# A change to a kernel

A Trainium2 kernel in raw Bass. Each change is traced through the code before it is run; then its result is given, and at the end why.

## The inputs

From the reference program:

~~~python
D_MODEL = 2048
BATCH = 1
SEQ = 256
DEPTH = 1
CHUNK = 64
D_MIX = D_MODEL
NORM_EPS = 1e-6
DSA_WIDTH = D_MIX // 2
DSA_HEAD_DIM = 128
DSA_HEADS = DSA_WIDTH // DSA_HEAD_DIM
IDX_HEADS = 16
IDX_DIM = 64
TOPK_MAX = 256
ROPE_THETA = 10000.0
RWKV_WIDTH = D_MIX - DSA_WIDTH
RWKV_HEAD_DIM = 64
RWKV_HEADS = RWKV_WIDTH // RWKV_HEAD_DIM
DECAY_LORA = 64
AICL_LORA = 64
GATE_LORA = 160
GN_EPS = 64e-5
N_GROUPS = 4
EXPERTS_PER_GROUP = 4
N_EXPERTS = N_GROUPS * EXPERTS_PER_GROUP
TOP_K_IN_GROUP = 2
D_EXPERT = 512
DSA_SPLITS = (DSA_WIDTH, DSA_WIDTH, DSA_WIDTH, IDX_HEADS * IDX_DIM, IDX_DIM, IDX_HEADS)
RWKV_SPLITS = (RWKV_WIDTH, DECAY_LORA, RWKV_WIDTH, RWKV_WIDTH, AICL_LORA, GATE_LORA)
DSA_COLS = sum(DSA_SPLITS)
RWKV_COLS = sum(RWKV_SPLITS)
IN_COLS = DSA_COLS + RWKV_COLS
A_HEADS = 8
A_EXPAND = 128
A_HEAD_V = 128
A_WIDTH = A_HEADS * A_EXPAND
A_CHUNK = 16
B_GROUPS = ((128, 1), (512, 4), (2048, 16))
B_HEADS_PER_GROUP = 4
B_HEAD_DIM = 64
C_WIDTH = 768
def setup_inputs(seed=0):
    out = dict(first_inputs(seed))
    for name, value in second_inputs(seed + 1).items():
        if name != "x":
            out[name + "_2"] = value
    return out
def setup_inputs(seed=0):
    import zlib
    import numpy as np
    out = dict(_drawn_inputs(seed))
    spreads = {}
    factors = {'q_gain': 7.277,
     'k_gain': 8.0,
     'k_k': 22.336,
     'k_a': 3.0,
     'ln_x_w': 6.824,
     'ln_x_b': 26.91,
     'b_route_group': 8.0,
     'b_route_expert': 29.315,
     'rel_bias_2': 49.662,
     'mix_norm_pre_2': 5.194,
     'mix_norm_post_2': 86.251,
     'b_gate_2': 37.926,
     'hgrn_norm_w_2': 53.989,
     'conv_b_2': 64.0,
     'conv_ln_g_2': 200.0,
     'conv_ln_b_2': 200.0,
     'mlp_norm_pre_2': 21.656,
     'mlp_norm_post_2': 88.651,
     'g_ffn': 4.797}
    for name, (base, spread) in spreads.items():
        noise = np.random.default_rng([zlib.crc32(name.encode()), seed]).standard_normal(out[name].shape)
        drawn = base * np.exp(spread * noise) if base else spread * noise
        out[name] = __import__('jax').numpy.asarray(drawn.astype(out[name].dtype))
    for name, factor in factors.items():
        out[name] = (out[name] * factor).astype(out[name].dtype)
    return out
~~~

## The kernel

This version passes the check below. Parts that the changes do not touch are left out, as marked.

~~~python
from contextlib import ExitStack
import numpy as np
import concourse.bass as bass
from concourse import mybir
F32 = mybir.dt.float32
F32R = mybir.dt.float32r
U32 = mybir.dt.uint32
ALU = mybir.AluOpType
ACT = mybir.ActivationFunctionType
AX = mybir.AxisListType
P = 128
D = 2048
S = 256
T = S // P
KT = D // P
# ... lines 16 to 18 left out
HD, NH = 128, 8
IH, ID = 16, 64
AW = NH * HD
# ... lines 22 to 29 left out
NG, EPG = 4, 4
NE = NG * EPG
FE = 512
SLICES = 16
GH, GK = 8, 128
GW = GH * GK
BH, BD = 12, 64
BGH = 4
BW = BH * BD
CW, CK = 768, 31
CT = CW // P
# ... lines 41 to 64 left out
        block = u // (2 * h) == w // (2 * h)
# ... lines 66 to 75 left out
    half = width // 2
# ... lines 77 to 103 left out
def over(ap, axis, n):
    a = ap.unsqueeze(axis)
    shape = list(a.shape)
    shape[axis] = n
    return a.broadcast_to(shape)
class Steps:
    def __init__(self, engine, sem):
        self.engine, self.sem, self.n = engine, sem, 0
    def __call__(self, ins):
        self.n += 1
        ins.then_inc(self.sem, 1)
        self.engine.wait_ge(self.sem, self.n)
        return ins
class Ring:
    def __init__(self, nc, sem, buf):
        self.buf = buf
        self.full = [sem(f"slot{i}_full") for i in range(RING)]
        self.free = [sem(f"slot{i}_free") for i in range(RING)]
        self.loads = self.uses = 0
    def load(self, sp, slot, src, k, cols=NB):
# ... lines 124 to 151 left out
    def __init__(self, stage, ring, act, body, plain=0, ready=None):
        self.ring, self.act, self.body, self.nc = ring, act, body, stage.chip.nc
        self.plain, self.count, self.ready = plain, body - plain, ready is not None
        self.w = [stage.sb(f"w_{n}", [P, 4, self.HALF, NB], F32R) for n in ("hi", "lo")]
        self.a = ready if self.ready else [stage.sb(f"a_{n}", [P, KT, S], F32R) for n in ("hi", "lo")]
        self.hi_done, self.lo_done, self.half_used, self.act_hi, self.act_lo = (
            stage.sem(n) for n in ("hi_done", "lo_done", "half_used", "act_hi", "act_lo"))
# ... lines 159 to 161 left out
    def begin_scalar(self, sc, cols=lambda j: NB):
# ... lines 163 to 167 left out
    def begin_vector(self, ve, cols=lambda j: NB):
# ... lines 169 to 177 left out
    def chunks(self, make, engine, i, first, last, cols=lambda j: NB):
# ... lines 179 to 184 left out
    def hi(self, sc, j, i, cols=NB):
        ring = self.ring
        sc.wait_ge(ring.full[j % RING], i * (16 * (self.body // RING)) + 16 * (ring.uses + j // RING + 1))
        for half in range(2):
# ... lines 189 to 195 left out
    def lo(self, ve, j, i, cols=NB):
        for half in range(2):
# ... lines 198 to 201 left out
    def use(self, pe, j, i, out, parts, k0, first, last, cols=NB, tiles=T):
        if not self.ready:
            pe.wait_ge(self.act_lo, k0 // KC + 1)
        for half in range(2):
# ... lines 206 to 222 left out
def inverse_root(nc, step, x, y, tmp, asked, rooted):
    step.engine.sem_inc(asked, 1)
    step.engine.wait_ge(rooted, 1)
    step(nc.vector.reciprocal(y, y))
    step(nc.vector.tensor_tensor(tmp, y, y, ALU.mult))
    step(nc.vector.tensor_tensor(tmp, tmp, x, ALU.mult))
    step(nc.vector.tensor_scalar(tmp, tmp, -0.5, 1.5, ALU.mult, ALU.add))
    step(nc.vector.tensor_tensor(y, y, tmp, ALU.mult))
def root(nc, x, y, asked, rooted):
    nc.scalar.wait_ge(asked, 1)
    nc.scalar.activation(y, x, ACT.Sqrt).then_inc(rooted, 1)
class Chip:
    def __init__(self, nc, ctx, dram):
        self.nc, self.dram = nc, dram
        self.psum = ctx.enter_context(nc.psum_tensor("psum", [P, 8, 512], F32))
        self.const = ctx.enter_context(nc.sbuf_tensor("const", [P, MAIN], F32))
        self.ring = Ring(nc, lambda n: ctx.enter_context(nc.semaphore(n)),
                         ctx.enter_context(nc.sbuf_tensor("ring", [P, RING, KC, NB], F32)))
        self.cols = ctx.enter_context(nc.sbuf_tensor("cols", [P, P], F32))
    def c(self, name):
        at, n = COL[name]
        return self.const[:, at:at + n]
class Stage:
    def __init__(self, chip, name):
        self.chip, self.name, self.ctx, self.sems = chip, name, ExitStack(), []
# ... lines 248 to 255 left out
    def sb(self, name, shape, dt=F32):
        return self.ctx.enter_context(self.chip.nc.sbuf_tensor(f"{self.name}_{name}", shape, dt))
    def sem(self, name):
        self.sems.append(self.chip.nc.alloc_semaphore(f"{self.name}_{name}"))
        return self.sems[-1]
    def steps(self, engine, name):
        return Steps(engine, self.sem(name))
CC = {}
# ... lines 264 to 266 left out
    CC[_k] = (_n, _r)
# ... lines 268 to 273 left out
        loaded, rows_in, turned, cleared, zeroed = (
            st.sem(n) for n in ("loaded", "rows_in", "turned", "cleared", "zeroed"))
# ... lines 276 to 289 left out
            def _(pe):
                for slot in range(RING):
                    pe.sem_inc(ring.free[slot], 1)
                pe.wait_ge(loaded, 16)
                pe.wait_ge(rows_in, 16 * len(CC))
                nc.tensor.transpose(chip.psum[:, 0, 0:NPAR], rows[0:NPAR, :],
                                    chip.c("ident")[0:NPAR, 0:NPAR]).then_inc(turned, 1)
            @block.vector
            def _(ve):
                nc.vector.memset(zero[:], 0.0).then_inc(cleared, 1)
                ve.wait_ge(turned, 1)
                nc.vector.tensor_copy(chip.cols[:, 0:NPAR], chip.psum[:, 0, 0:NPAR]).then_inc(cleared, 1)
            @block.scalar
            def _(sc):
                at, n = CC["c_2"]
                sc.wait_ge(cleared, 2)
                nc.scalar.activation(chip.cols[:, at:at + n], chip.psum[:, 0, at:at + n], ACT.Silu)
def normed(chip, name, x, out, gain, shift=None):
    nc = chip.nc
    with Stage(chip, name) as st:
        y, mean, scale = st.sb("y", [P, T, D]), st.sb("mean", [P, T]), st.sb("scale", [P, T])
        tmp = st.sb("tmp", [P, T])
        summed, dve, asked, rooted, scaled, turned, left, left2 = (
            st.sem(n) for n in ("summed", "dve", "asked", "rooted", "scaled", "turned", "left", "left2"))
# ... lines 314 to 353 left out
def project(chip, name, act, weights, width, dst, first_row, next_weights, modulate=False):
# ... lines 355 to 359 left out
    cols = lambda j: width if j % kinds == 0 else NB
# ... lines 361 to 374 left out
            def _(sp):
                ring.rest(sp, weights, iters, body)
                ring.first(sp, next_weights)
# ... lines 378 to 427 left out
                def copy(b, i):
                    ring.done(ve, (b + 1) * block_ - 1, i, body)
                    ve.wait_ge(stored[b], i * (16 * kinds) + 16 * kinds)
                    nc.vector.tensor_copy(out[:, b], chip.psum[:, b * T:(b + 1) * T, 0:width]).then_inc(copied[b], 1)
                    if modulate:
                        nc.vector.tensor_copy(mod_rows[:, b], chip.psum[0:2, per * T + b]).then_inc(copied[b], 1)
# ... lines 434 to 455 left out
            tmp = sb("tmp", [P, T, AW])
# ... lines 457 to 459 left out
            cs, csi = sb("cs", [P, 2, T, HD // 2]), sb("csi", [P, 2, T, ID // 2])
            ss = sb("ss", [P, 2, T, NH])
            rs, rt = sb("rs", [P, 2, T, NH]), sb("rt", [P, 2, T, NH])
# ... lines 463 to 561 left out
            acc = sb("acc", [P, T, S])
# ... lines 563 to 711 left out
    nc, d, bank = chip.nc, chip.dram, chip.psum
# ... lines 713 to 720 left out
    half = lambda i: slice(H * i, H * i + H)
# ... lines 722 to 741 left out
        tmp = y
# ... lines 743 to 962 left out
                        mm = nc.tensor.transpose(bank[0:n, j, t * P:(t + 1) * P], cur[:, t, at:at + n], chip.c("ident"))
# ... lines 964 to 1144 left out
        sq, v = kk, tall(v)
        lnr = part(4).rearrange("p (j n) -> p j n", j=2)
        rows_in, dve, asked, rooted, ready, turned, left = (
            st.sem(n) for n in ("rows_in4", "dve4", "asked4", "rooted4", "ready4", "turned4", "left4"))
        with nc.Block() as block:
            @block.sync
            def _(sp):
                sp.dma_start(lnr[:, 0], row(d["ln_x_w"])).then_inc(rows_in, 16)
                sp.dma_start(lnr[:, 1], row(d["ln_x_b"])).then_inc(rows_in, 16)
# ... lines 1154 to 1172 left out
            def _(pe):
                pe.wait_ge(ready, 1)
                for g in range(4):
                    for q in range(4):
                        kt, t = 2 * g + q // T, q % T
                        mm = nc.tensor.transpose(bank[:, g, q * P:(q + 1) * P], sq[:, t, kt * P:(kt + 1) * P], chip.c("ident"))
                    mm.then_inc(turned, 1)
            @block.scalar
            def _(sc):
                root(nc, stat[:], norm[:], asked, rooted)
                for g in range(4):
                    sc.wait_ge(turned, g + 1)
                    nc.scalar.copy(mixT[:, NH + 2 * g:NH + 2 * g + 2], bank[:, g].rearrange("p (k s) -> p k s", k=2)).then_inc(left, 1)
def square_product(chip, st, act, weights, next_weights, load, begin, leave):
    ring, bank = chip.ring, chip.psum
    body = KT // KC * (D // NB)
    left = st.sem("left")
# ... lines 1190 to 1193 left out
        def _(sp):
            load(sp)
            ring.rest(sp, weights, 1, body)
            if next_weights is not None:
                ring.first(sp, next_weights)
# ... lines 1199 to 1208 left out
        def _(sc):
            split.begin_scalar(sc)
            split.chunks(split.hi, sc, 0, 2, body)
        @block.vector
        def _(ve):
            split.begin_vector(ve)
            begin(ve)
            for b in range(D // NB):
                split.chunks(split.lo, ve, 0, b * KC + 2, min(b * KC + KC + 2, body))
                ring.done(ve, b * KC + KC - 1, 0, body)
                leave(slice(b * NB, (b + 1) * NB), bank[:, pair(b)]).then_inc(left, 1)
# ... lines 1220 to 1231 left out
    nc, bank = chip.nc, chip.psum
    with Stage(chip, name) as st:
        mean, scale, tmp = st.sb("mean", [P, T]), st.sb("scale", [P, T]), st.sb("tmp", [P, T])
        summed, dve, asked, rooted, scaled, turned, hi_made, lo_made = (
            st.sem(n) for n in ("summed", "dve", "asked", "rooted", "scaled", "turned", "hi_made", "lo_made"))
# ... lines 1237 to 1275 left out
    def __init__(self, ctx, nc):
        sb = lambda n, s, dt=F32: ctx.enter_context(nc.sbuf_tensor(f"rt_{n}", s, dt))
        self.parts = [sb(f"a_{n}", [P, KT, S], F32R) for n in ("hi", "lo")]
        self.slot_parts = [sb(f"s_{n}", [P, KT, SLOTS], F32R) for n in ("hi", "lo")]
        self.order = sb("order", [P, NG], mybir.dt.int32)
        self.share, self.slot_share = sb("share", [P, T, EPG]), sb("slot_share", [P, NG, EPG])
def route(chip, y, rt, back, gain):
    nc, d, bank = chip.nc, chip.dram, chip.psum
    N = NG + NE
# ... lines 1285 to 1289 left out
        lg, gmax, gsum, gp = (st.sb(n, s) for n, s in (("lg", [P, T, N]), ("gmax", [P, T]), ("gsum", [P, T]),
                                                        ("gp", [P, T, NG])))
# ... lines 1292 to 1294 left out
        tmp = st.sb("tmp", [P, T, NG, EPG])
# ... lines 1296 to 1310 left out
            def _(sp):
                sp.dma_start(w[:, :, 0:NG], d["w_route_group"][0].rearrange("(k p) n -> p k n", p=P)).then_inc(w_in, 16)
                sp.dma_start(w[:, :, NG:], d["w_route_expert"][0].rearrange("(k p) n -> p k n", p=P)).then_inc(w_in, 16)
                sp.dma_start(b[:, 0:NG], row(d["b_route_group"])).then_inc(b_in, 16)
                sp.dma_start(b[:, NG:], row(d["b_route_expert"])).then_inc(b_in, 16)
                sp.dma_start(masks[:], d["consts"][:, RT0:NCONST]).then_inc(masks_in, 16)
# ... lines 1317 to 1332 left out
                    nc.tensor.matmul(bank[:, 2, 0:NG], chip.c("ones"), pick[:, t], start=(t == 0), stop=(t == T - 1))
                nc.tensor.matmul(bank[:, 2, NG:2 * NG], mask("rt_ahead"), pick[:, 0], start=True, stop=True)
                nc.tensor.matmul(bank[:, 2, 2 * NG:3 * NG], chip.c("ones"), pick[:, 0], start=True, stop=False)
# ... lines 1336 to 1453 left out
ROUNDS = ((1, 0), (1, 1), (1, 2), (0, 0), (1, 3), (2, 0), (2, 1), (0, 1),
          (2, 2), (2, 3), (3, 0), (0, 2), (3, 1), (3, 2), (3, 3), (0, 3))
def experts(chip, x1, rt, back, he, sums, source, next_weights):
    nc, ring, bank = chip.nc, chip.ring, chip.psum
    n_up, one = 8, 12
    last = len(ROUNDS) - 1
# ... lines 1460 to 1466 left out
    with Stage(chip, "moe") as st:
        split = Split(st, ring, None, body, ready=rt.parts)
        heT = [st.sb(f"heT_{n}", [P, KC, S], F32R) for n in ("hi", "lo")]
        act_done, he_done, turned, heT_hi, heT_lo, added, placed, returned = (
            st.sem(n) for n in ("act_done", "he_done", "turned", "heT_hi", "heT_lo", "added", "placed", "returned"))
# ... lines 1472 to 1479 left out
        with nc.Block() as block:
# ... lines 1481 to 1569 left out
            def _(ve):
# ... lines 1571 to 1590 left out
                def add(s, b, j):
                    n, cols = rows(s), slice(b * NB, (b + 1) * NB)
                    ring.done(ve, j, 0, body)
                    if rank(s) == 0:
                        ins = nc.vector.tensor_tensor(x1[:, :, cols], x1[:, :, cols], bank[:, low(s, b):low(s, b) + 2],
                                                      ALU.add)
                    elif ROUNDS[s][1] == 0:
                        ins = nc.vector.tensor_copy(sums[0:n, cols], bank[0:n, low(s, b)])
                    else:
                        ve.wait_ge(added, 4 * s)
                        ins = nc.vector.tensor_tensor(sums[0:n, cols], sums[0:n, cols], bank[0:n, low(s, b)], ALU.add)
# ... lines 1602 to 1625 left out
def feed_forward(chip, act, out, weights, per):
    nc, ring, bank = chip.nc, chip.ring, chip.psum
    n_up = 4
    one = n_up + KC
    body, last = one * per, SLICES - 1
    rounds, left = divmod(last, per)
    pair = lambda b: 4 if b % 2 == 0 else 6
    base = lambda e: n_up + e * one
    at = lambda i, e, step, first: i * (per * step) + (e * step + first)
    with Stage(chip, "mlp") as st:
# ... lines 1636 to 1638 left out
        act_done, he_done, turned, heT_hi, heT_lo, added = (
            st.sem(n) for n in ("act_done", "he_done", "turned", "heT_hi", "heT_lo", "added"))
# ... lines 1641 to 1647 left out
        with nc.Block() as block:
            @block.sync
            def _(sp):
                ring.rest(sp, weights, SLICES // per, body)
# ... lines 1652 to 1671 left out
                def step(i, e):
                    up(i, base(e))
                    down(i, e, base(e) + n_up)
                    pe.wait_ge(added, at(i, e, 4, 4))
                    turn_he(i, e)
# ... lines 1677 to 1682 left out
            def _(sc):
# ... lines 1684 to 1688 left out
                def turned_hi(i, e):
                    sc.wait_ge(turned, at(i, e, 1, 1))
                    for k in range(2):
                        ins = nc.scalar.copy(heT[0][:, 2 * k:2 * k + 2], bank[:, 4 + k].rearrange("p (k s) -> p k s", k=2))
                    ins.then_inc(heT_hi, 1)
                def step(i, e):
                    turned_hi(i, e)
                    hi(i, base(e), 2, 6)
                    f(i, e, base(e) + 3)
                    hi(i, base(e), 6, one + 2)
# ... lines 1699 to 1706 left out
            def _(ve):
# ... lines 1708 to 1711 left out
                def turned_lo(i, e):
                    ve.wait_ge(heT_hi, at(i, e, 1, 1))
                    for k in range(2):
                        ks = slice(2 * k, 2 * k + 2)
                        ins = nc.vector.tensor_tensor(heT[1][:, ks], bank[:, 4 + k].rearrange("p (k s) -> p k s", k=2),
# ... lines 1717 to 1724 left out
                def step(i, e):
                    turned_lo(i, e)
                    lo(i, base(e), 2, n_up + 2)
                    f(i, e)
                    for b in range(4):
                        lo(i, base(e), n_up + 2 + b, n_up + 3 + b)
                        add(i, e, b, base(e) + n_up + b)
                ve.sem_inc(added, 1)
                ve.sem_inc(he_done, 1)
# ... lines 1734 to 1743 left out
def turn(nc, pe, bank, ident, src, turned):
    for q, x in enumerate(src):
        mm = nc.tensor.transpose(bank[:, q * P:(q + 1) * P], x, ident)
    mm.then_inc(turned, 1)
def modulation_columns(chip, modc):
    nc, d = chip.nc, chip.dram
    n = 6 * KT
    with Stage(chip, "modc") as st:
        rows, lo, bias = (st.sb(x, [n, P]) for x in ("rows", "lo", "bias"))
        loaded, dve, ready, turned = (st.sem(x) for x in ("loaded", "dve", "ready", "turned"))
        with nc.Block() as block:
            @block.sync
            def _(sp):
                for a, x in enumerate((rows, lo)):
                    sp.dma_start(x[:], d["mod"][a:a + 1].rearrange("a (r p) -> (a r) p", p=P)).then_inc(loaded, 16)
                sp.dma_start(bias[:], d["b_ada_2"].rearrange("a (r p) -> (a r) p", p=P)).then_inc(loaded, 16)
            @block.vector
            def _(ve):
# ... lines 1762 to 1765 left out
                ve.sem_inc(ready, 1)
                ve.wait_ge(turned, 1)
                step(nc.vector.tensor_copy(modc[:], chip.psum[:, 0, 0:n]))
                for part, name in ((1, "mix_norm_pre_2"), (4, "mlp_norm_pre_2")):
                    g = modc[:, part * KT:(part + 1) * KT]
                    at = CC[name][0]
                    step(nc.vector.scalar_tensor_tensor(g, g, 1.0, chip.cols[:, at:at + KT], ALU.add, ALU.mult))
            @block.tensor
# ... lines 1774 to 1780 stand in the diff
    with Stage(chip, "hg") as st:
# ... lines 1782 to 1788 stand in the diff
        stat, rs, nt = (st.sb(n, [P, T, GH]) for n in ("stat", "rs", "nt"))
        mask = lambda n: masks[:, COL[n][0] - HG0:COL[n][0] - HG0 + P]
        (qz_in, rest_in, dve, act, asked_e, silu, turned, left, ready, sent, exps, scaled, made, taken, asked, rooted,
         out_made, done, turned2, left2) = (
            st.sem(n) for n in ("qz_in", "rest_in", "dve", "act", "asked_e", "silu", "turned", "left", "ready", "sent",
# ... lines 1794 to 1799 left out
        sq = kh[:].rearrange("p g s -> p (g s)").rearrange("p (t n) -> p t n", t=T)
        turns = [([af[:, t, g * P:(g + 1) * P] for g in (2 * i, 2 * i + 1) for t in range(T)], z[:, 2 * i:2 * i + 2])
                 for i in range(GH // 2)]
        turns += [([aq[:, t, g * P:(g + 1) * P] for g in (2 * i, 2 * i + 1) for t in range(T)], qT[:, 2 * i:2 * i + 2])
                  for i in range(GH // 2)]
        def halves(a, h):
            b = a[:].rearrange("p g (n b) -> p (g n) b", b=2 * h)
            return b[:, :, 0:h], b[:, :, h:2 * h]
# ... lines 1808 to 1825 stand in the diff
                    sc.wait_ge(turned, g + 1)
                    nc.scalar.copy(dst, bank[:, g % 4].rearrange("p (k s) -> p k s", k=2)).then_inc(left, 1)
                sc.wait_ge(left, len(turns))
                step(nc.scalar.activation(kT[:], z[:], ACT.Sigmoid, scale=-1.0))
# ... lines 1830 to 1833 left out
                sc.sem_inc(sent, 1)
# ... lines 1835 to 1838 left out
                sc.sem_inc(sent, 1)
# ... lines 1840 to 1842 left out
                sc.sem_inc(sent, 1)
                sc.wait_ge(asked_e, 4)
                step(nc.scalar.activation(suf[:], suf[:], ACT.Ln))
                sc.sem_inc(sent, 1)
                for lvl in range(LEVELS):
                    h = 1 << lvl
                    sc.wait_ge(ready, lvl + 1)
# ... lines 1850 to 1853 left out
                root(nc, stat[:], rs[:], asked, rooted)
                for g in range(GH // 2):
                    sc.wait_ge(turned2, g + 1)
                    nc.scalar.copy(yT[:, 2 * g:2 * g + 2], bank[:, g].rearrange("p (k s) -> p k s", k=2)).then_inc(left2, 1)
# ... lines 1858 to 1863 stand in the diff
                ve.sem_inc(asked_e, 1)
                ve.wait_ge(sent, 1)
                step(nc.vector.reciprocal(lb[:], e[:]))
                step(nc.vector.tensor_tensor(e[:], e[:], lb[:], ALU.mult))
                step(nc.vector.tensor_tensor(lb[:], e[:], e[:], ALU.subtract))
# ... lines 1869 to 1873 left out
                ve.sem_inc(asked_e, 1)
# ... lines 1875 to 1880 left out
                ve.sem_inc(asked_e, 1)
                ve.wait_ge(sent, 3)
                step(nc.vector.tensor_scalar(suf[:], suf[:], 1.0, None, ALU.add))
                ve.sem_inc(asked_e, 1)
                ve.wait_ge(sent, 4)
# ... lines 1886 to 1892 stand in the diff
                    ve.wait_ge(made, n + 1)
                    for b in range(4):
                        step(nc.vector.copy_predicated(at[:, 4 * b:4 * b + 4], over(mask(name), 1, 4).bitcast(U32),
                                                       bank[:, 4 * (n % 2) + b].rearrange("p (m n) -> p m n", m=4)))
                    ve.sem_inc(taken, 1)
                for lvl in range(LEVELS):
# ... lines 1899 to 1902 left out
                    ve.sem_inc(scaled, 1)
                    if lvl < LEVELS - 1:
                        total = pre[:].rearrange("p g (n b) -> p (g n) b", b=2 * h)
                        first, second = total[:, :, h - 1], total[:, :, 2 * h - 1]
                        lo, hi = halves(suf, h)[0], halves(pre, h)[1]
                        step(nc.vector.tensor_tensor(lo, lo, over(second, 2, h), ALU.add))
                        step(nc.vector.tensor_tensor(hi, hi, over(first, 2, h), ALU.add))
# ... lines 1910 to 1916 stand in the diff
                step(nc.vector.tensor_tensor(sq, o, o, ALU.mult))
                hd = lambda a: a.rearrange("p t (g k) -> p t g k", g=GH)
                step(nc.vector.tensor_reduce(stat[:], hd(sq), AX.X, ALU.add))
                step(nc.vector.tensor_scalar(stat[:], stat[:], 1.0 / GK, 1e-6, ALU.mult, ALU.add))
                inverse_root(nc, step, stat[:], rs[:], nt[:], asked, rooted)
                step(nc.vector.tensor_tensor(hd(o), hd(o), over(rs[:], 3, GK), ALU.mult))
                for t in range(T):
                    step(nc.vector.tensor_tensor(hd(o)[:, t], hd(o)[:, t], over(normw[:], 1, GH), ALU.mult))
                step(nc.vector.tensor_tensor(o, o, og[:], ALU.mult))
# ... lines 1926 to 1931 stand in the diff
                        pe.wait_ge(silu, 1)
                    if g >= 4:
# ... lines 1934 to 1939 stand in the diff
                    if n:
                        pe.wait_ge(scaled, n)
                    if n >= 2:
                        pe.wait_ge(taken, n - 1)
                    for g in range(GH):
# ... lines 1945 to 1951 left out
                pe.wait_ge(taken, LEVELS + 1)
                for t in range(T):
                    for g in range(GH):
                        o_ = bank[:, 4 + 2 * t + g // 4, (g % 4) * P:(g % 4 + 1) * P]
                        mm = nc.tensor.matmul(o_, at[:, g * T + t], v[:, t, g * GK:(g + 1) * GK], start=True, stop=(t == 0))
                        if t:
                            mm = nc.tensor.matmul(o_, at01[:, g], v[:, 0, g * GK:(g + 1) * GK], start=False, stop=True)
                mm.then_inc(out_made, 1)
                pe.wait_ge(done, 1)
# ... lines 1961 to 1967 stand in the diff
    with Stage(chip, "da") as st:
        q, k, v = (st.sb(n, [P, T, BW]) for n in "qkv")
        qT, kT = st.sb("qT", [P, BW // P, S]), st.sb("kT", [P, BW // P, S])
        bias = [st.sb(f"bias{t}", [P, BH, (t + 1) * P]) for t in range(T)]
        keys = lambda t: (t + 1) * P
        with ExitStack() as inner:
# ... lines 1974 to 1976 left out
            tab_in, qkv_in, dve, wide, made, vecs, stored, back, turned, left = (
                st.sem(n) for n in ("tab_in", "qkv_in", "dve", "wide", "made", "vecs", "stored", "back", "turned", "left"))
            turns = [([x[:, t, i * P:(i + 1) * P] for i in (2 * g, 2 * g + 1) for t in range(T)], dst[:, 2 * g:2 * g + 2])
                     for x, dst in ((q, qT), (k, kT)) for g in range(BW // P // 2)]
            with nc.Block() as block:
                @block.sync
                def _(sp):
# ... lines 1984 to 1991 left out
                    for t in range(T):
                        skew = bass.AP(rows.tensor, S - 1 - P * t, [[BVEC - 1, P], [P * BVEC, BH], [1, keys(t)]])
                        sp.dma_start(bias[t][:], skew).then_inc(back, 16)
                    sp.wait_ge(back, 32)
                @block.vector
                def _(ve):
# ... lines 1998 to 2001 left out
                    ve.sem_inc(wide, 1)
# ... lines 2003 to 2006 left out
                def _(sc):
                    for g, (_, dst) in enumerate(turns):
                        sc.wait_ge(turned, g + 1)
                        nc.scalar.copy(dst, bank[:, g % 4].rearrange("p (k s) -> p k s", k=2)).then_inc(left, 1)
# ... lines 2011 to 2027 left out
        dve, lg, masked, expd, normd, pt, pt_left, ov, ov_left = (
            st.sem(n) for n in ("dve2", "lg", "masked", "expd", "normd", "pt", "pt_left", "ov", "ov_left"))
        with nc.Block() as block:
            @block.tensor
            def _(pe):
# ... lines 2033 to 2062 left out
                    mm.then_inc(ov, 1)
                for m in range(len(items) + 1):
                    if m < len(items):
# ... lines 2066 to 2071 stand in the diff
                    if m < len(items):
                        t, _ = items[m]
# ... lines 2074 to 2076 left out
                        nc.scalar.activation(prob[:, m % 3, :, 0:keys(t)], logit[:, m % 3, :, 0:keys(t)], ACT.Exp,
                                             bias=most[:, m % 3], accum_out=total[:, m % 3]).then_inc(expd, 1)
                    if m >= 1:
# ... lines 2080 to 2084 left out
                        for b in range((NG3 * (t + 1) + 3) // 4):
                            w = min(4, NG3 * (t + 1) - 4 * b)
                            ins = nc.scalar.copy(probT[:, n % 2, 4 * b:4 * b + w].rearrange("p i n -> p (i n)"),
                                                 bank[:, 2 + 2 * (n % 2) + b, 0:w * P])
                        ins.then_inc(pt_left, 1)
                        sc.wait_ge(ov, n + 1)
                        rows = slice(BD * (s % 2), BD * (s % 2) + BD)
                        nc.scalar.copy(yT[rows, GH + s // 2, t * P:(t + 1) * P], bank[rows, 6 + n % 2, 0:P]).then_inc(ov_left, 1)
            @block.vector
            def _(ve):
                step = Steps(ve, dve)
                for m in range(len(items) + 1):
# ... lines 2097 to 2109 left out
                    if m >= 1:
                        n = m - 1
                        t, _ = items[n]
                        ve.wait_ge(expd, n + 1)
# ... lines 2114 to 2196 stand in the diff
    span = ((0, GH, 6), (GH, GH + 2, 0), (GH + 2, KT, 2))
    with Stage(chip, "mg") as st:
# ... lines 2199 to 2203 left out
        b_in, sig, used, taken, dve, turned, left, left2 = (
            st.sem(n) for n in ("b_in", "sig", "used", "taken", "dve", "turned", "left", "left2"))
        with nc.Block() as block:
            @block.sync
            def _(sp):
                ring.rest(sp, weights, rounds, body)
                ring.first(sp, next_weights)
            @block.tensor
            def _(pe):
                split.begin_tensor(pe)
                with pe.Fori(0, rounds) as i:
# ... lines 2215 to 2218 left out
                            nc.tensor.matmul(bank[:, 2 * b + t], chip.c("ones")[0:1, :], brow[0:1, b],
                                             start=True, stop=False)
# ... lines 2221 to 2223 left out
                    for c in range(KC):
# ... lines 2225 to 2232 left out
                        if c == 2:
                            pe.wait_ge(sig, i * 3 + 2)
                        ring.use(pe, 3 * KC + c, i, body, work)
                for g in range(KT // 2):
                    if g == 0:
                        pe.wait_ge(taken, rounds + 1)
# ... lines 2239 to 2295 left out
def residual(chip, name, x, y, part, post):
    nc, d = chip.nc, chip.dram
    with Stage(chip, name) as st:
        gate, lo, bias, weight = (st.sb(n, [P, D]) for n in ("gate", "lo", "bias", "weight"))
        junk = st.sb("junk", [P, D])
        ss, rs, nt = (st.sb(n, [P, T]) for n in ("ss", "rs", "nt"))
        loaded, dve, summed, asked, rooted = (st.sem(n) for n in ("loaded", "dve", "summed", "asked", "rooted"))
        with nc.Block() as block:
            @block.sync
            def _(sp):
                at = slice(part * D, (part + 1) * D)
                sp.dma_start(gate[:], row(d["mod"][0:1, at])).then_inc(loaded, 16)
                sp.dma_start(lo[:], row(d["mod"][1:2, at])).then_inc(loaded, 16)
                sp.dma_start(bias[:], row(d["b_ada_2"][:, at])).then_inc(loaded, 16)
                sp.dma_start(weight[:], row(d[post])).then_inc(loaded, 16)
            @block.scalar
            def _(sc):
                for t in range(T):
                    nc.scalar.activation(junk[:], y[:, t], ACT.Square, accum_out=ss[:, t:t + 1]).then_inc(summed, 1)
                    sc.wait_ge(summed, t + 1)
                root(nc, ss[:], rs[:], asked, rooted)
# ... lines 2317 to 2365 left out
def program(nc, d):
    src = load_order(d)
    with ExitStack() as ctx:
        chip = Chip(nc, ctx, d)
        load_parameters(chip, src["win"])
        gain = lambda n: chip.cols[:, CC[n][0]:CC[n][0] + KT]
        actT = ctx.enter_context(nc.sbuf_tensor("actT", [P, KT, S], F32))
        with Stage(chip, "load_x") as st:
            x0, x0_in = st.sb("x", [P, T, D]), st.sem("x_in")
            with nc.Block() as block:
                @block.sync
                def _(sp):
                    sp.dma_start(x0[:], d["x"][0].rearrange("(t p) n -> p t n", p=P)).then_inc(x0_in, 16)
                    sp.wait_ge(x0_in, 16)
# ... lines 2380 to 2383 left out
        x1 = ctx.enter_context(nc.sbuf_tensor("x1", [P, T, D], F32))
        mix_output(chip, actT, x1, src["wout"])
        with ExitStack() as moe:
# ... lines 2387 to 2390 left out
            back = y[:, 0, T * FE:T * FE + (NG - 1) * S].rearrange("p (r s) -> p r s", s=S)
            route(chip, y, rt, back, gain("g_ffn"))
            experts(chip, x1, rt, back, he, sums, src["moe"], src["win2"])
        h2T = ctx.enter_context(nc.sbuf_tensor("h2T", [P, KT, S], F32))
        with nc.sbuf_tensor("modc", [P, 6 * KT], F32) as modc:
            part = lambda j: modc[:, j * KT:(j + 1) * KT]
# ... lines 2397 to 2405 stand in the diff
            residual(chip, "res1", x1, y1, 2, "mix_norm_post_2")
            normed(chip, "norm_mlp", x1, h2T, part(4), part(3))
            y2 = actT[:].rearrange("p (t k) s -> p t (k s)", t=T)
            with nc.Block() as block:
                @block.vector
                def _(ve):
                    nc.vector.memset(y2, 0.0)
            feed_forward(chip, h2T, y2, src["mlp"], 2)
            residual(chip, "res2", x1, y2, 5, "mlp_norm_post_2")
        with Stage(chip, "store_x") as st:
            stored = st.sem("stored")
            with nc.Block() as block:
                @block.sync
                def _(sp):
                    sp.dma_start(d["out"][0].rearrange("(t p) n -> p t n", p=P), x1[:]).then_inc(stored, 16)
                    sp.wait_ge(stored, 16)
# ... lines 2422 to 2428 left out
def declare(nc, arrays):
# ... lines 2430 to 2433 left out
    d["proj2"] = nc.dram_tensor("proj2", (S, IN2), F32, kind="Internal").ap()
# ... lines 2435 to 2453 left out
~~~

## The check

Each version is built for the chip and then run in the instruction-level simulator with its race detector on. The run must end, and the outputs must be finite and agree with the reference within bounds. A version can fail by a data race, a semaphore race, a deadlock, NaN or inf, wrong values, a read of memory that it has not written, or a refusal by the build. The simulator fills memory that was never written with NaN and refuses most reads of bytes that still belong to an earlier tile.

## Change 1, to the kernel above

~~~diff
--- before.py
+++ after.py
@@ -1774,7 +1774,7 @@
             def _(pe):
                 pe.wait_ge(ready, 1)
                 nc.tensor.transpose(chip.psum[:, 0, 0:n], rows[:], chip.c("ident")[0:n, 0:n]).then_inc(turned, 1)
-def hgrn(chip, yT):
+def hgrn(chip, yT, cv):
     nc, d, bank = chip.nc, chip.dram, chip.psum
     part = lambda j: d["proj2"][:, j * GW:(j + 1) * GW].rearrange("(t p) n -> p t n", p=P)
     LEVELS = 8
@@ -1782,7 +1782,10 @@
         v, og = st.sb("v", [P, T, GW]), st.sb("og", [P, T, GW])
         qT, kT, pre, suf = (st.sb(n, [P, GH, S]) for n in ("qT", "kT", "pre", "suf"))
         qh, kh = st.sb("qh", [P, GH, S]), st.sb("kh", [P, GH, S])
-        at, at01 = st.sb("at", [P, GH * T, P]), st.sb("at01", [P, GH, P])
+        pairs = st.sb("pairs", [P, GH * T + GH, P])
+        at, at01 = pairs[:, 0:GH * T], pairs[:, GH * T:]
+        glu = pairs[:].rearrange("p m n -> p (m n)")
+        ca, cg = (glu[:, j * T * CW:(j + 1) * T * CW].rearrange("p (t n) -> p t n", t=T) for j in range(2))
         masks = st.sb("masks", [P, RT0 - HG0])
         normw = st.sb("normw", [P, GK])
         lb, la, l1, e = (st.sb(n, [P, GH]) for n in ("lb", "la", "l1", "e"))
@@ -1808,18 +1811,33 @@
         with nc.Block() as block:
             @block.sync
             def _(sp):
+                sp.dma_start(cv.taps, d["conv_w_2"][0]).then_inc(cv.taps_in, 16)
+                for x, c0, arrived in ((cg, cv.C0 + CW, cv.g_in), (ca, cv.C0, cv.a_in)):
+                    sp.dma_start(x, d["proj2"][:, c0:c0 + CW].rearrange("(t p) n -> p t n", p=P)).then_inc(arrived, 16)
                 sp.dma_start(af, part(1)).then_inc(qz_in, 16)
                 sp.dma_start(aq, part(0)).then_inc(qz_in, 16)
                 sp.dma_start(v[:], part(2)).then_inc(rest_in, 16)
                 sp.dma_start(og[:], part(3)).then_inc(rest_in, 16)
                 sp.dma_start(masks[:], d["consts"][:, HG0:RT0]).then_inc(rest_in, 16)
                 sp.dma_start(normw[:], row(d["hgrn_norm_w_2"])).then_inc(rest_in, 16)
+            @block.gpsimd
+            def _(po):
+                po.wait_ge(cv.padded, 1)
+                po.wait_ge(cv.tap_left, 1)
+                po.wait_ge(cv.left, CT // 2)
+                cv.take(po, 0, 22)
             @block.scalar
             def _(sc):
                 step = Steps(sc, act)
+                sc.wait_ge(cv.g_in, 16)
+                nc.scalar.activation(cg, cg, ACT.Sigmoid).then_inc(cv.sig, 1)
                 sc.wait_ge(qz_in, 32)
                 step(nc.scalar.activation(aq, aq, ACT.Silu))
                 sc.sem_inc(silu, 1)
+                for c in range(CT // 2):
+                    sc.wait_ge(cv.turned, c + 2)
+                    nc.scalar.copy(cv.uT[:, 2 * c:2 * c + 2, cv.PAD:],
+                                   bank[:, 4 + c].rearrange("p (k s) -> p k s", k=2)).then_inc(cv.left, 1)
                 sc.wait_ge(rest_in, 64)
                 step(nc.scalar.activation(og[:], og[:], ACT.Silu))
                 for g, (_, dst) in enumerate(turns):
@@ -1858,6 +1876,12 @@
             @block.vector
             def _(ve):
                 step = Steps(ve, dve)
+                nc.vector.memset(cv.uT[:, :, 0:cv.PAD], 0.0).then_inc(cv.padded, 1)
+                ve.wait_ge(cv.sig, 1)
+                ve.wait_ge(cv.a_in, 16)
+                nc.vector.tensor_tensor(ca, ca, cg, ALU.mult).then_inc(cv.glu, 1)
+                ve.wait_ge(cv.turned, 1)
+                nc.vector.tensor_copy(cv.tapT[:].rearrange("p c k -> p (c k)"), bank[:, 7, 0:CT * CK]).then_inc(cv.tap_left, 1)
                 at_, n = CC["hgrn_lb_logits_2"]
                 logits = chip.cols[:, at_:at_ + n]
                 step(nc.vector.tensor_tensor(e[:], logits, logits, ALU.subtract))
@@ -1886,7 +1910,8 @@
                 step(nc.vector.tensor_tensor(pre[:], pre[:], over(la[:], 2, S), ALU.max))
                 step(nc.vector.tensor_tensor(pre[:], pre[:], suf[:], ALU.add))
                 step(nc.vector.memset(suf[:], 0.0))
-                step(nc.vector.memset(at[:], 0.0))
+                ve.wait_ge(cv.left, CT // 2)
+                step(nc.vector.memset(at, 0.0))
                 ve.sem_inc(ready, 1)
                 ve.wait_ge(rest_in, 64)
                 def take(n, name):
@@ -1910,7 +1935,7 @@
                         ve.sem_inc(ready, 1)
                     take(lvl, "hg_diag" if lvl == 0 else f"hg{lvl - 1}")
                 ve.wait_ge(made, LEVELS + 1)
-                step(nc.vector.tensor_copy(at01[:].rearrange("p (b g) n -> p b (g n)", b=2), bank[:, 0:2]))
+                step(nc.vector.tensor_copy(at01.rearrange("p (b g) n -> p b (g n)", b=2), bank[:, 0:2]))
                 ve.sem_inc(taken, 1)
                 ve.wait_ge(out_made, 1)
                 step(nc.vector.tensor_copy(o.rearrange("p t (b n) -> p (t b) n", b=2), bank[:, 4:8]))
@@ -1926,6 +1951,15 @@
                 ve.sem_inc(done, 1)
             @block.tensor
             def _(pe):
+                pe.wait_ge(cv.taps_in, 16)
+                for c in range(CT):
+                    mm = nc.tensor.transpose(bank[:, 7, c * CK:(c + 1) * CK], cv.taps[:, c * P:(c + 1) * P],
+                                             chip.c("ident")[0:CK, 0:CK])
+                mm.then_inc(cv.turned, 1)
+                pe.wait_ge(cv.glu, 1)
+                for c in range(CT // 2):
+                    turn(nc, pe, bank[:, 4 + c], chip.c("ident"),
+                         [ca[:, t, k * P:(k + 1) * P] for k in (2 * c, 2 * c + 1) for t in range(T)], cv.turned)
                 pe.wait_ge(qz_in, 32)
                 for g, (src, _) in enumerate(turns):
                     if g == GH // 2:
@@ -1934,6 +1968,8 @@
                         pe.wait_ge(left, g - 3)
                     turn(nc, pe, bank[:, g % 4], chip.c("ident"), src, turned)
                 pe.wait_ge(left, len(turns))
+                pe.wait_ge(cv.left, CT // 2)
+                pe.wait_ge(cv.tap_left, 1)
                 pe.wait_ge(ready, 1)
                 for n in range(LEVELS + 1):
                     q, k = (qT, kT) if n == 0 else (qh, kh)
@@ -1961,7 +1997,7 @@
                 for g in range(GH // 2):
                     turn(nc, pe, bank[:, g], chip.c("ident"),
                          [o[:, t, k * P:(k + 1) * P] for k in (2 * g, 2 * g + 1) for t in range(T)], turned2)
-def dilated_attention(chip, yT):
+def dilated_attention(chip, yT, cv):
     nc, d, bank = chip.nc, chip.dram, chip.psum
     NG3, B0 = len(GROUPS), 4 * GW
     part = lambda j: d["proj2"][:, B0 + j * BW:B0 + (j + 1) * BW].rearrange("(t p) n -> p t n", p=P)
@@ -2066,6 +2102,9 @@
                         logits(m)
                     if m >= 1:
                         output(m - 1)
+            @block.gpsimd
+            def _(po):
+                cv.take(po, 22, CK)
             @block.scalar
             def _(sc):
                 for m in range(len(items) + 1):
@@ -2114,83 +2153,71 @@
                         step(nc.vector.reciprocal(total[:, n % 3], total[:, n % 3]))
                         x = prob[:, n % 3, :, 0:keys(t)]
                         nc.vector.tensor_scalar(x, x, total[:, n % 3], None, ALU.mult).then_inc(normd, 1)
-def convolution(chip, yT):
-    nc, d, bank = chip.nc, chip.dram, chip.psum
-    C0 = 4 * GW + 3 * BW
-    PAD = CK - 1
-    col = lambda n: chip.cols[:, CC[n][0]:CC[n][0] + CT]
-    out = yT[:, GH + 2:GH + 2 + CT]
-    with Stage(chip, "cv") as st:
-        a, g = st.sb("a", [P, T, CW]), st.sb("g", [P, T, CW])
-        uT, acc, sq = st.sb("uT", [P, CT, PAD + S]), st.sb("acc", [P, CT, S]), st.sb("sq", [P, CT, S])
-        taps, tapT = st.sb("taps", [CK, CW]), st.sb("tapT", [P, CT, CK])
-        mean, var, rs, nt = (st.sb(n, [P, S]) for n in ("mean", "var", "rs", "nt"))
-        ag_in, taps_in, dve, sig, glu, turned, left, summed, centred, asked, rooted, ready = (
-            st.sem(n) for n in ("ag_in", "taps_in", "dve", "sig", "glu", "turned", "left", "summed", "centred", "asked",
-                                "rooted", "ready"))
-        with nc.Block() as block:
-            @block.sync
-            def _(sp):
-                sp.dma_start(taps[:], d["conv_w_2"][0]).then_inc(taps_in, 16)
-                for x, at in ((a, C0), (g, C0 + CW)):
-                    sp.dma_start(x[:], d["proj2"][:, at:at + CW].rearrange("(t p) n -> p t n", p=P)).then_inc(ag_in, 16)
-            @block.tensor
-            def _(pe):
-                pe.wait_ge(taps_in, 16)
-                for c in range(CT):
-                    mm = nc.tensor.transpose(bank[:, 3, c * CK:(c + 1) * CK], taps[:, c * P:(c + 1) * P],
-                                             chip.c("ident")[0:CK, 0:CK])
-                mm.then_inc(turned, 1)
-                pe.wait_ge(glu, 1)
-                for c in range(CT // 2):
-                    turn(nc, pe, bank[:, c], chip.c("ident"),
-                         [a[:, t, k * P:(k + 1) * P] for k in (2 * c, 2 * c + 1) for t in range(T)], turned)
-                for n in range(2):
-                    pe.wait_ge(centred, n + 1)
+class Convolution:
+    C0, PAD = 4 * GW + 3 * BW, CK - 1
+    def __init__(self, chip, st, yT):
+        self.chip, self.out = chip, yT[:, GH + 2:GH + 2 + CT]
+        self.uT, self.tapT = st.sb("uT", [P, CT, self.PAD + S]), st.sb("tapT", [P, CT, CK])
+        self.tmp = st.sb("tmp", [P, CT // 2, S])
+        self.taps = self.tmp[0:CK].rearrange("p c s -> p (c s)")
+        (self.taps_in, self.g_in, self.a_in, self.sig, self.glu, self.turned, self.left, self.padded, self.tap_left,
+         self.tapped) = (st.sem(n) for n in ("taps_in", "g_in", "a_in", "sig", "glu", "turned", "left", "padded", "tap_left",
+                                             "tapped"))
+    def col(self, n):
+        return self.chip.cols[:, CC[n][0]:CC[n][0] + CT]
+    def take(self, po, first, last):
+        gp, step, n = self.chip.nc.gpsimd, Steps(po, self.tapped), CT // 2
+        step.n = first and self.taken
+        for j in range(first, last):
+            for half in range(2):
+                cs = slice(half * n, half * n + n)
+                for c in range(half * n, half * n + n):
+                    x, w = self.uT[:, c, j:j + S], self.tapT[:, c, j:j + 1]
+                    if j == 0:
+                        ins = gp.tensor_scalar(self.out[:, c], x, w, self.col("conv_b_2")[:, c:c + 1], ALU.mult, ALU.add)
+                    else:
+                        ins = gp.tensor_scalar(self.tmp[:, c - half * n], x, w, None, ALU.mult)
+                step(ins)
+                if j:
+                    step(gp.tensor_tensor(self.out[:, cs], self.out[:, cs], self.tmp[:], ALU.add))
+        self.taken = step.n
+    def back(self):
+        chip, nc, bank, acc, col = self.chip, self.chip.nc, self.chip.psum, self.out, self.col
+        with Stage(chip, "cvb") as st:
+            sq = st.sb("sq", [P, CT, S])
+            mean, var, rs, nt = (st.sb(n, [P, S]) for n in ("mean", "var", "rs", "nt"))
+            dve, summed, centred, asked, rooted, ready = (
+                st.sem(n) for n in ("dve", "summed", "centred", "asked", "rooted", "ready"))
+            with nc.Block() as block:
+                @block.tensor
+                def _(pe):
+                    for n in range(2):
+                        if n:
+                            pe.wait_ge(centred, 1)
+                        for c in range(CT):
+                            mm = nc.tensor.matmul(bank[:, 4 + n, 0:S], chip.c("ones"), (acc, sq)[n][:, c],
+                                                  start=(c == 0), stop=(c == CT - 1))
+                        mm.then_inc(summed, 1)
+                @block.scalar
+                def _(sc):
+                    root(nc, var[:], rs[:], asked, rooted)
+                    sc.wait_ge(ready, 1)
                     for c in range(CT):
-                        mm = nc.tensor.matmul(bank[:, 4 + n, 0:S], chip.c("ones"), (acc, sq)[n][:, c],
-                                              start=(c == 0), stop=(c == CT - 1))
-                    mm.then_inc(summed, 1)
-            @block.scalar
-            def _(sc):
-                sc.wait_ge(ag_in, 32)
-                nc.scalar.activation(g[:], g[:], ACT.Sigmoid).then_inc(sig, 1)
-                for c in range(CT // 2):
-                    sc.wait_ge(turned, c + 2)
-                    nc.scalar.copy(uT[:, 2 * c:2 * c + 2, PAD:], bank[:, c].rearrange("p (k s) -> p k s", k=2)).then_inc(left, 1)
-                root(nc, var[:], rs[:], asked, rooted)
-                sc.wait_ge(ready, 1)
-                for c in range(CT):
-                    nc.scalar.activation(out[:, c], acc[:, c], ACT.Silu, scale=col("conv_ln_g_2")[:, c:c + 1],
-                                         bias=col("conv_ln_b_2")[:, c:c + 1])
-            @block.vector
-            def _(ve):
-                step = Steps(ve, dve)
-                step(nc.vector.memset(uT[:, :, 0:PAD], 0.0))
-                ve.wait_ge(sig, 1)
-                nc.vector.tensor_tensor(a[:], a[:], g[:], ALU.mult).then_inc(glu, 1)
-                ve.wait_ge(turned, 1)
-                step(nc.vector.tensor_copy(tapT[:].rearrange("p c k -> p (c k)"), bank[:, 3, 0:CT * CK]))
-                ve.wait_ge(left, CT // 2)
-                for j in range(CK):
-                    for c in range(CT):
-                        x, w = uT[:, c, j:j + S], tapT[:, c, j:j + 1]
-                        if j == 0:
-                            ins = nc.vector.tensor_scalar(acc[:, c], x, w, col("conv_b_2")[:, c:c + 1], ALU.mult, ALU.add)
-                        else:
-                            ins = nc.vector.scalar_tensor_tensor(acc[:, c], x, w, acc[:, c], ALU.mult, ALU.add)
-                    step(ins)
-                ve.sem_inc(centred, 1)
-                ve.wait_ge(summed, 1)
-                step(nc.vector.tensor_scalar(mean[:], bank[:, 4, 0:S], 1.0 / CW, None, ALU.mult))
-                step(nc.vector.tensor_tensor(acc[:], acc[:], over(mean[:], 1, CT), ALU.subtract))
-                step(nc.vector.tensor_tensor(sq[:], acc[:], acc[:], ALU.mult))
-                ve.sem_inc(centred, 1)
-                ve.wait_ge(summed, 2)
-                step(nc.vector.tensor_scalar(var[:], bank[:, 5, 0:S], 1.0 / CW, 1e-6, ALU.mult, ALU.add))
-                inverse_root(nc, step, var[:], rs[:], nt[:], asked, rooted)
-                step(nc.vector.tensor_tensor(acc[:], acc[:], over(rs[:], 1, CT), ALU.mult))
-                ve.sem_inc(ready, 1)
+                        nc.scalar.activation(acc[:, c], acc[:, c], ACT.Silu, scale=col("conv_ln_g_2")[:, c:c + 1],
+                                             bias=col("conv_ln_b_2")[:, c:c + 1])
+                @block.vector
+                def _(ve):
+                    step = Steps(ve, dve)
+                    ve.wait_ge(summed, 1)
+                    step(nc.vector.tensor_scalar(mean[:], bank[:, 4, 0:S], 1.0 / CW, None, ALU.mult))
+                    step(nc.vector.tensor_tensor(acc[:], acc[:], over(mean[:], 1, CT), ALU.subtract))
+                    step(nc.vector.tensor_tensor(sq[:], acc[:], acc[:], ALU.mult))
+                    ve.sem_inc(centred, 1)
+                    ve.wait_ge(summed, 2)
+                    step(nc.vector.tensor_scalar(var[:], bank[:, 5, 0:S], 1.0 / CW, 1e-6, ALU.mult, ALU.add))
+                    inverse_root(nc, step, var[:], rs[:], nt[:], asked, rooted)
+                    step(nc.vector.tensor_tensor(acc[:], acc[:], over(rs[:], 1, CT), ALU.mult))
+                    ve.sem_inc(ready, 1)
 def merge(chip, hT, yT, weights, next_weights):
     nc, ring, d, bank = chip.nc, chip.ring, chip.dram, chip.psum
     body, rounds = 16, D // NB
@@ -2397,9 +2424,11 @@
             modulation_columns(chip, modc)
             normed(chip, "norm_mix2", x1, h2T, part(1), part(0))
             project(chip, "proj2", h2T, src["win2"], W2, d["proj2"], 0, src["merge"])
-            hgrn(chip, actT)
-            dilated_attention(chip, actT)
-            convolution(chip, actT)
+            with Stage(chip, "cv") as st:
+                cv = Convolution(chip, st, actT)
+                hgrn(chip, actT, cv)
+                dilated_attention(chip, actT, cv)
+                cv.back()
             y1 = h2T[:].rearrange("p (t k) s -> p t (k s)", t=T)
             merge(chip, h2T, actT, src["merge"], src["wo"])
             output_product(chip, actT, y1, src["wo"], src["mlp"])
~~~

### Trace

1. Hunks in order.
- `hgrn` takes `cv`.
- `at`, `at01` become views of `pairs` [P, 24, 128]; `ca`, `cg` alias the same bytes.
- Sync: DMAs into `cv.taps`, `cg`, `ca` (`taps_in`, `g_in`, `a_in`). New GpSimd block runs taps 0 to 21. Scalar: Sigmoid on `cg` (`sig`), copies of banks 4 to 6 into `uT` (`cv.left`).
- Vector: pad memset (`padded`), `ca*cg` (`glu`), bank 7 into `tapT` (`tap_left`).
- `memset(at)` now follows `cv.left >= 3`.
- `at01` copy loses `[:]`.
- PE: six transposes into bank 7, three turns into banks 4 to 6 (`cv.turned`).
- PE waits `cv.left`, `tap_left` before the levels.
- `dilated_attention` gains a GpSimd block for taps 22 to 30.
- `convolution` becomes `Convolution`: accumulation in `yT[:, 10:16]`, `tmp` aliasing `taps`, `back()` in place.
- `program` wraps the three calls in stage "cv".

2. Shapes. `pairs` holds 24·128 = 3072 floats per partition; `T*CW` = 1536, so `ca` is 0:1536 and `cg` 1536:3072. `at` is 0:2048, `at01` 2048:3072. `tmp` is [P, 3, 256], flattened to 768 = CW, matching `taps` [31, 768]. Bank 7 takes 6·31 = 186 columns. All fit exactly.

3. Can `at` be cleared while `ca` or `cg` is live? `cg` is last read by the vector product, `ca` by PE turns. `memset(at)` follows `ve.wait_ge(cv.left, 3)`; each `left` follows `cv.turned >= c+2`, raised on the last transpose of turn c. The Trainium skill, "PSUM — Partial Sum Buffer", states that matmuls start and complete in program order. The product's completion raises `glu`, which PE waits on first. The chain orders both. `at01` is written later, after `made >= 9`.

4. `cv.turned` counts: 1 after the taps, 2, 3, 4 after turns c = 0, 1, 2. Vector waits 1 for bank 7; scalar waits 2, 3, 4 for banks 4, 5, 6. PE alone increments it, each time on a transpose, and these complete in program order, so each value has one meaning.

5. Bank conflicts. Vector reads bank 7 while PE writes 4 to 6; scalar reads bank 4+c while PE writes later banks or 0 to 3. The level matmuls use `4*(n%2)+b`, hence banks 4 to 7 for odd n, and come after `pe.wait_ge(cv.left, 3)` and `pe.wait_ge(cv.tap_left, 1)`. Those two lines cover the reuse.

6. A cycle? Scalar: `g_in`, Sigmoid, `qz_in`, Silu, then `cv.turned`. PE needs `glu`, which needs `sig` and `a_in`, both raised earlier. Vector's `cv.left` wait needs only those scalar copies, which precede all `asked_e` traffic. PE's old turns need `left` from scalar, which arrives after the three new copies. Every wait is reachable.

7. GpSimd first reads. `uT[:, :, 0:30]` comes from the memset (`padded`), `uT[:, :, 30:]` from copies (`left` = 3), `tapT` from `tap_left`. Window j:j+256 ends at 286 for j = 30, the width of `uT`. `tmp` overwrites `taps`, whose reader is the first PE group; `tap_left` follows `cv.turned >= 1`. Operands are all SBUF, so GpSimd touches no PSUM.

8. `take` by hand. j = 0, half 0: three writes `out[:, 0..2]`, `step` on the last, `tapped` = 1; half 1: `tapped` = 2. j = 1, half 0: three writes `tmp[:, 0]`, `tmp[:, 1]`, `tmp[:, 2]`, increment on the third (3), wait, then the add reads all of `tmp` and `out[:, 0:3]` (4), wait. j = 21 ends at 2 + 21·4 = 86. In the second call `step.n = 22 and self.taken` = 86; `tapped` belongs to stage "cv", still open, so it holds 86. j = 22 waits 87; j = 30 ends at 122. In the first call `0 and ...` yields 0 without reading `taken`. Counts agree.

9. Does the increment on the third instruction cover the first two? The Trainium skill, "GPSIMD Engine Reference", warns that consecutive Pool instructions are no barrier between cores, and says an instruction completes once all eight cores have landed their writes; core k serves the same 16 partitions of every instruction and starts the next after finishing its share. So completion of the third implies each core finished the first two, and the add reads only partitions its own core wrote. The warning concerns cross-partition reads, which do not occur. The overwrite of `tmp` in the next half follows the add's own wait.

10. `out` against other writers of `actT`. `hgrn` writes tiles 0 to 7; attention writes `GH + s // 2`, tiles 8 and 9 by the `span` entry `(GH, GH + 2, 0)`; the convolution owns 10 to 15. The loop giving `s` is left out. The ranges are disjoint as printed, and `proj2` reads `h2T`, not `actT`.

11. Removed waits. `back()` drops `centred >= 1` before the first sum. The sum reads `acc`, finished by GpSimd in the previous block; no semaphore links them, so order rests on block ends, as it does for the memset of `y2` before `feed_forward`. The block-end code and `Stage` exit lines are left out. GpSimd itself waits for `tapped` = 122 before leaving its block, so its writes have landed when it arrives there. Within `back()`: `centred` 1 follows the `sq` step; `summed` 1 precedes the in-place subtraction; `summed` 2 precedes the later scaling; `ready` precedes the in-place Silu, one instruction per disjoint `c`.

12. Neighbours. Sigmoid on `cg` and Silu on `aq` touch different bytes. On vector, memset, product and `tapT` copy write different tensors, each with an increment that is consumed. Where `af`, `aq`, `o` alias is left out; the printed lines tie none to `pairs`.

13. Values. Tap sum: x·w0 + b, then products added in the order j = 1 to 30, fp32. Only the separate rounding of product and sum may differ. Normalisation is unchanged.

14. Space during `hgrn`, per partition: `uT` 6·286·4 = 6864, `tapT` 744, `tmp` 3072, 10680 bytes more; `pairs` equals `at` plus `at01` at 12288. The same growth applies in attention. Printed tenants: `v`, `og`, six [8, 256] tensors 64 KiB, `pairs` 12, `actT`, `x1`, `h2T` 48. `RING`, `MAIN`, the masks and `z` are left out, so no total can be formed. The aliasing into `pairs` keeps 12 KiB from being added. Ten more semaphores stay open.

15. Legality. GpSimd `tensor_scalar` with one or two fp32 [P, 1] pointers in SBUF, `mult` and `add`; `tensor_tensor` add in SBUF. Whether the builder accepts pointer scalars on GpSimd, the Trainium skill does not say. Port sharing with vector only blocks per instruction.

16. Weighing. No fault follows from the printed lines. The riskiest new access is `memset(at)` over `ca`/`cg`, closed by `ve.wait_ge(cv.left, CT // 2)`; next is the add reading `tmp` after one increment for three writes, closed by `step(ins)`. Remaining possibilities are a refusal for space or operands, then a reported race on the GpSimd writes. The forecast is a pass.

Verdict before the run: it passes the check (chance of passing: 66 in 100).

### Result

The version passed the check. It also gave the right result on a Trainium2 chip.

## Why change 1 passed

A near version failed with a semaphore race:

~~~text
SemaphoreRace: Activation (I-13320) waits for semaphore $150 cv_ag_in >= 16, which can be met by SP (I-13044) (incremented it to 16) and also by SP (I-13045) (incremented it to 32): on hardware the wait may pass after either.
~~~

From that version to this one:

~~~diff
--- before.py
+++ after.py
@@ -1813,6 +1813,6 @@
             def _(sp):
                 sp.dma_start(cv.taps, d["conv_w_2"][0]).then_inc(cv.taps_in, 16)
-                for x, c0 in ((cg, cv.C0 + CW), (ca, cv.C0)):
-                    sp.dma_start(x, d["proj2"][:, c0:c0 + CW].rearrange("(t p) n -> p t n", p=P)).then_inc(cv.ag_in, 16)
+                for x, c0, arrived in ((cg, cv.C0 + CW, cv.g_in), (ca, cv.C0, cv.a_in)):
+                    sp.dma_start(x, d["proj2"][:, c0:c0 + CW].rearrange("(t p) n -> p t n", p=P)).then_inc(arrived, 16)
                 sp.dma_start(af, part(1)).then_inc(qz_in, 16)
                 sp.dma_start(aq, part(0)).then_inc(qz_in, 16)
@@ -1830,5 +1830,5 @@
             def _(sc):
                 step = Steps(sc, act)
-                sc.wait_ge(cv.ag_in, 16)
+                sc.wait_ge(cv.g_in, 16)
                 nc.scalar.activation(cg, cg, ACT.Sigmoid).then_inc(cv.sig, 1)
                 sc.wait_ge(qz_in, 32)
@@ -1879,5 +1879,5 @@
                 nc.vector.memset(cv.uT[:, :, 0:cv.PAD], 0.0).then_inc(cv.padded, 1)
                 ve.wait_ge(cv.sig, 1)
-                ve.wait_ge(cv.ag_in, 32)
+                ve.wait_ge(cv.a_in, 16)
                 nc.vector.tensor_tensor(ca, ca, cg, ALU.mult).then_inc(cv.glu, 1)
                 ve.wait_ge(cv.turned, 1)
@@ -2161,6 +2161,6 @@
         self.tmp = st.sb("tmp", [P, CT // 2, S])
         self.taps = self.tmp[0:CK].rearrange("p c s -> p (c s)")
-        (self.taps_in, self.ag_in, self.sig, self.glu, self.turned, self.left, self.padded, self.tap_left,
-         self.tapped) = (st.sem(n) for n in ("taps_in", "ag_in", "sig", "glu", "turned", "left", "padded", "tap_left",
+        (self.taps_in, self.g_in, self.a_in, self.sig, self.glu, self.turned, self.left, self.padded, self.tap_left,
+         self.tapped) = (st.sem(n) for n in ("taps_in", "g_in", "a_in", "sig", "glu", "turned", "left", "padded", "tap_left",
                                              "tapped"))
     def col(self, n):
~~~

The easiest place to break was the pair of loads into `cg` and `ca`. The old `convolution` sent both to one semaphore, and `sc.wait_ge(ag_in, 32)` asked for the full count, which protected it. Moved into `hgrn`, the Sigmoid is meant to start once `cg` alone has landed. The change gives each load its own semaphore: `.then_inc(arrived, 16)` with `cv.g_in` and `cv.a_in`, met by `sc.wait_ge(cv.g_in, 16)` and `ve.wait_ge(cv.a_in, 16)`. Each 16 now has one source.

The near version kept one `ag_in` and had `sc.wait_ge(cv.ag_in, 16)`. The message names that wait: Activation I-13320 on `cv_ag_in >= 16` can be met by SP I-13044 or I-13045, likely the `cg` load and the `ca` load in loop order.

The rule is in the message and in the Trainium skill, "DMA: Bandwidth & Descriptors": when two DMAs in flight share a semaphore, completions from the later one can fill the count before the earlier has landed, so, unless the later one's increment is ordered after the wait or after the increments that the wait counts, only the full sum or a separate semaphore is safe. On a chip the Sigmoid could have read a partly loaded `cg` (not run).

The other shared semaphores on these engines wait for the total: `qz_in` 32 for two loads, `rest_in` 64 for four. The reuse of `ca` and `cg` as `at` is closed by `ve.wait_ge(cv.left, CT // 2)`.

The trace in hindsight. The forecast was right. Steps 3, 5 and 8 carried it: the alias order, the bank reuse and the `tapped` counts 86 and 122 recount correctly. The trace never tested the load semaphores: `g_in` and `a_in` appear in steps 1 and 6 for listing and reachability, and step 16 ranked `memset(at)` first, missing the wait that failed in the near version. Steps 10, 11, 12 and 14 rested on left-out lines; step 15 left the builder open. The result settles space, the GpSimd pointer scalars, the block-end order before `back()` and the single increment for three `tmp` writes as accepted by the check.

To carry over. When moved code starts a consumer after one of several DMAs instead of after all, check that its wait is on a semaphore raised by that DMA alone, or asks for the full sum of 16 per DMA, or else that each increment it does not count is ordered after the wait or after the increments it counts.
